# A change to a kernel

A Trainium2 kernel in raw Bass. Each change is traced through the code before it is run; then its result is given, and at the end why.

## The inputs

From the reference program:

~~~python
D_MODEL = 1024
BATCH = 1
SEQ = 256
DEPTH = 2
EPS = 1e-6
ROPE_THETA = 10000.0
MIX_WIDTH = 1024
RET_HEADS = 4
RET_HEAD_DIM = 128
RET_WIDTH = RET_HEADS * RET_HEAD_DIM
RET_CHUNK = 128
HGRN_HEADS = 4
HGRN_DK = 128
HGRN_DV = 128
HGRN_WIDTH = HGRN_HEADS * HGRN_DK
HGRN_CHUNK = 64
AB_IN = 4 * RET_WIDTH + 4 * HGRN_WIDTH
SB_HEADS = 4
SB_HEAD_DIM = 128
SB_WIDTH = SB_HEADS * SB_HEAD_DIM
DIFF_HEADS = 4
DIFF_QK_DIM = 64
DIFF_V_DIM = 128
DIFF_WIDTH = DIFF_HEADS * DIFF_V_DIM
CD_IN = 3 * SB_WIDTH + 3 * DIFF_WIDTH
Q_BLOCK = 128
N_GROUPS = 4
EXPERTS_PER_GROUP = 8
N_EXPERTS = N_GROUPS * EXPERTS_PER_GROUP
TOP_K = 2
EXPERT_FF = 512
ROW_BLOCK = 256
kernel_name = "hybrid_ret_hgrn2_stickbreak_diffattn_hiermoe"
F32 = jnp.float32
~~~

The reference program's inputs, by name, type and shape:

~~~text
x: float32 [1, 256, 1024]
positions: int32 [1, 256]
norm_mix: float32 [2, 1024]
norm_ffn: float32 [2, 1024]
w_in_ab: float32 [1, 1024, 4096]
w_out_ab: float32 [1, 1024, 1024]
ret_gnorm: float32 [1, 4, 128]
hgrn_lb_logits: float32 [3, 512]
hgrn_onorm: float32 [1, 4, 128]
w_in_cd: float32 [1, 1024, 3072]
w_out_cd: float32 [1, 1024, 1024]
diff_qnorm: float32 [1, 64]
diff_knorm: float32 [1, 64]
diff_lam_q1: float32 [1, 64]
diff_lam_k1: float32 [1, 64]
diff_lam_q2: float32 [1, 64]
diff_lam_k2: float32 [1, 64]
diff_subln: float32 [1, 128]
router_group_w: float32 [2, 1024, 4]
router_group_b: float32 [2, 4]
router_expert_w: float32 [2, 1024, 32]
router_expert_b: float32 [2, 32]
w_gate: float32 [2, 32, 1024, 512]
w_up: float32 [2, 32, 1024, 512]
w_down: float32 [2, 32, 512, 1024]
~~~

## The kernel

This version passes the check below. Parts that the changes do not touch are left out, as marked.

~~~python
from contextlib import ExitStack
import math
import numpy as np
import concourse.bass as bass
from concourse import mybir
ALU = mybir.AluOpType
ACT = mybir.ActivationFunctionType
F32 = mybir.dt.float32
I32 = mybir.dt.int32
AX = mybir.AxisListType.X
P = 128
SEQ = 256
D = 1024
LOG_EXP = "natural_log_exp_and_others"
TC = SEQ // P
KC = D // P
# ... lines 17 to 21 left out
NSUB = SEQ // SUB
# ... lines 23 to 25 left out
N_EXPERTS = N_GROUPS * PER_GROUP
# ... lines 27 to 31 left out
OVER_ROUNDS = SEQ // SLOTS - 1
FIRST_CONSTS = P + 96
KEPT_CONSTS = FIRST_CONSTS + 2 * P + SEQ + 32 + N_EXPERTS
# ... lines 35 to 39 left out
UNITS_IN = (8, 6)
# ... lines 41 to 58 left out
TRI = 384
# ... lines 60 to 62 left out
def shape_constants():
    p = np.arange(P)[:, None]
    f128, f256 = np.arange(P)[None, :], np.arange(SEQ)[None, :]
# ... lines 66 to 71 left out
    parts["ones"] = np.ones((P, SEQ))
# ... lines 73 to 96 left out
def build(nc, t, where, const_width, stop_after=4):
    with ExitStack() as ctx:
# ... lines 99 to 104 left out
        consts = sb("consts", [P, KEPT_CONSTS])
# ... lines 106 to 111 left out
        psum = ctx.enter_context(nc.psum_tensor("psum", [P, 8, 512], F32))
# ... lines 113 to 121 left out
        hT = part("last", KC * SEQ, "p (c t) -> p c t", c=KC)
        gain = part("last", D)
        def const(name):
            a, b = where[name]
            if b <= KEPT_CONSTS:
                return consts[:, a:b]
            tables, start = (masks0, KEPT_CONSTS) if b <= LAYER1_CONSTS else (masks1, LAYER1_CONSTS)
            return tables[:, a - start:b - start]
        ident, before, from_on = const("ident"), const("before"), const("from_on")
# ... lines 131 to 148 left out
        LAYER1_CONSTS = where["strict"][0]
        masks0 = part("mix", LAYER1_CONSTS - KEPT_CONSTS)
# ... lines 151 to 161 left out
        masks1 = part("mix1", const_width - LAYER1_CONSTS)
# ... lines 163 to 166 left out
        y_sb = sb("y_sb", [P, D])[:, :]
        near_k = by_head(y_sb)
        rt = sb("rt", [P, 512])[:, :]
        rank = sb("rank", [P, TC, N_EXPERTS + TILE])[:, :, :]
        wtab = sb("wtab", [P, TC, N_EXPERTS + TILE])[:, :, :]
        picked = sb("picked", [P, TC, N_EXPERTS])[:, :, :]
        xT = mixed[:, 0, :].rearrange("p (c s) -> p c s", c=KC)
        act_h = mixed[:, 1, 0:FF].rearrange("p (c s) -> p c s", c=FC)
        actT = mixed[:, 1, FF:2 * FF].rearrange("p (c s) -> p c s", c=FC)
        rw = sb("rw", [P, 2, KC, 36])
        rb = sb("rb", [P, 2, 36])
        gcol = sb("gcol", [P, 2, KC])
        lbt = sb("lbt", [P, 3, HEADS])
        lbw = sb("lbw", [P, 4, HEADS])
        dg = sb("dg", [P, 2, 64])
        dlam = sb("dlam", [P, 4, 64])
        subln = sb("subln", [P, HD])
        over_i = sb("over_i", [P, 2], I32)
        names = ["small_landed", "x_landed", "first_landed", "pos_landed", "lb_landed", "masks_landed", "consts_landed", "gain_landed", "gain_used", "unit_used", "stored",
                 "act_turn", "dve_turn", "rope_args", "rope_ready", "pos_ready",
                 "squares", "normed", "h_turned", "hT_ready", "lb_in", "lb_exp",
                 "f_sig", "f_ready", "f_log", "cum_ready", "q_sig", "mid_in", "mid_exp", "level_in", "level_exp", "near_ready",
                 "levels_ready", "scores_done", "st_ready", "pv_done", "sq_out", "out_used",
                 "roped", "turned", "turned_sb", "val_ready", "gate_sig", "gated", "mix_turned", "mixT_ready",
                 "out_first", "added", "finished", "finished_first",
                 "stick_abs", "stick_log", "stick_l", "stick_r", "stick_arg", "stick_a",
                 "diff_in", "diff_max", "diff_exp", "diff_a", "diff_turned", "diff_aT", "lam_dot", "lam_exp",
                 "logits_done", "group_max", "group_exp", "top_diff", "top_exp", "picked_ready", "ranks_done",
                 "route_ready", "norm_sq", "root_in", "root_out", "router_ready", "x_turned", "xT_first", "xT_second"]
        S = {n: sem(n) for n in names}
        proj_used = [sem(f"proj_used{i}") for i in range(2)]
        unit_landed = [sem(f"unit_landed{i}") for i in range(RING + WIDE)]
        over_landed = {(l, i): sem(f"over{l}_landed{i}") for l in range(2) for i in range(OVER_BUFFERS)}
        MOE_NAMES = ["sel_ready", "gathered", "xT_ready", "sig_ready", "act_ready",
                     "turned", "actT_ready", "y_ready", "spread_done", "round_done", "added",
                     "turn", "used"]
        M = {l: {n: sem(f"moe{l}_{n}") for n in MOE_NAMES} for l in range(2)}
# ... lines 204 to 206 left out
        for l in range(2):
            in_turn += [(l, n, p) for n, p in enumerate(PLACES_IN[l] + PLACES_OUT)]
            in_turn += [(l, UNITS_IN[l] + UNITS_OUT + u, PLACES_MOE[u % len(PLACES_MOE)]) for u in range(n_moe)]
        def unit_base(layer):
            return layer * (UNITS_IN[0] + UNITS_OUT + n_moe)
        def moe_base(layer):
            return unit_base(layer) + UNITS_IN[layer] + UNITS_OUT
# ... lines 214 to 217 left out
        def expert_unit(layer, u):
            return UNITS_IN[layer] + UNITS_OUT + u
# ... lines 220 to 239 left out
        def wait_projected(eng, n):
            eng.wait_ge(S["unit_used"], n if n <= UNITS_IN[0] else unit_base(1) + n - UNITS_IN[0])
# ... lines 242 to 246 left out
        def _(sp):
            w_in = (t["w_in_ab"], t["w_in_cd"])
            w_out = (t["w_out_ab"], t["w_out_cd"])
            def load_unit(layer, n, dst_cols, src):
                if unit_free(layer, n):
                    sp.wait_ge(S["unit_used"], unit_free(layer, n))
                sp.dma_start(dst_cols(slot(layer, n)), src).then_inc(unit_landed[unit_place(layer, n)], 16)
# ... lines 254 to 263 left out
                    load_unit(layer, expert_unit(layer, u), lambda s: s, src)
            def group_source(layer, quad, j):
                w, rows = (("w_gate", KC), ("w_up", KC), ("w_down", FC))[j // 2]
                part_ = slice((j % 2) * (rows // 2), (j % 2 + 1) * (rows // 2))
                src = t[w][layer, bass.ds(quad * TILE, TILE)].rearrange("e (p c) n -> p e c n", c=rows)[:, :, part_, :]
                return src.rearrange("p e c n -> p e (c n)")
            sp.dma_start(x[:, :, :], t["x"].rearrange("b (c p) d -> p (b c) d", p=P)).then_inc(S["x_landed"], 16)
            sp.dma_start(consts[:, 0:FIRST_CONSTS], t["consts"][:, 0:FIRST_CONSTS]).then_inc(S["first_landed"], 16)
            sp.dma_start(gain[:, :], t["norm_mix"][0:1, :].broadcast_to([P, D])).then_inc(S["gain_landed"], 16)
            def load_in(layer, n):
                b = BLOCKS[layer][n]
                src = w_in[layer][0].rearrange("(p c) n -> p c n", c=KC)[:, :, b * 512:(b + 1) * 512]
                load_unit(layer, n, lambda s: s.rearrange("p (c n) -> p c n", c=KC), src)
            load_in(0, 0)
            with nc.allow_non_contiguous_dma("small tables"):
                sp.dma_start(pos_i[:, :], t["positions"].rearrange("b (c p) -> p (b c)", p=P)).then_inc(S["pos_landed"], 16)
# ... lines 280 to 285 stand in the diff
                    (retg[:, 1, :], t["hgrn_onorm"].rearrange("a h d -> a (h d)").broadcast_to([P, GROUP_W])),
                    (dg[:, 0, :], t["diff_qnorm"].broadcast_to([P, 64])),
                    (dg[:, 1, :], t["diff_knorm"].broadcast_to([P, 64])),
                    (dlam[:, 0, :], t["diff_lam_q1"].broadcast_to([P, 64])),
                    (dlam[:, 1, :], t["diff_lam_k1"].broadcast_to([P, 64])),
                    (dlam[:, 2, :], t["diff_lam_q2"].broadcast_to([P, 64])),
                    (dlam[:, 3, :], t["diff_lam_k2"].broadcast_to([P, 64])),
                    (subln[:, :], t["diff_subln"].broadcast_to([P, HD])),
                ]
                for l in range(2):
                    small_loads.append((gcol[:, l, :], t["norm_ffn"][l].rearrange("(c p) -> p c", p=P)))
                    small_loads.append((rw[:, l, :, 0:4], t["router_group_w"][l].rearrange("(c p) n -> p c n", p=P)))
                    small_loads.append((rw[:, l, :, 4:36], t["router_expert_w"][l].rearrange("(c p) n -> p c n", p=P)))
                    small_loads.append((rb[:, l, 0:4], t["router_group_b"][l:l + 1, :].broadcast_to([P, 4])))
                    small_loads.append((rb[:, l, 4:36], t["router_expert_b"][l:l + 1, :].broadcast_to([P, 32])))
                for dst, src in small_loads:
                    sp.dma_start(dst, src).then_inc(S["small_landed"], 16)
# ... lines 303 to 309 stand in the diff
                    sp.dma_start(masks1, t["consts"][:, LAYER1_CONSTS:]).then_inc(S["masks_landed"], 16)
                sp.wait_ge(S["gain_used"], 2 * layer + 1)
                sp.dma_start(gain[:, :], t["norm_ffn"][layer:layer + 1, :].broadcast_to([P, D])).then_inc(S["gain_landed"], 16)
                for n in range(UNITS_OUT):
                    src = w_out[layer][0, 512 * n:512 * (n + 1), :].rearrange("(c p) n -> p c n", p=P)
                    load_unit(layer, UNITS_IN[layer] + n, lambda s: s.rearrange("p (c n) -> p c n", c=4), src)
                mb = moe_base(layer)
                for u in range(4):
                    load_expert_unit(layer, u)
                sp.wait_ge(S["gated"], 2 * (layer + 1))
                for u in range(4, 10):
                    load_expert_unit(layer, u)
                sp.wait_ge(S["logits_done"], layer + 1)
                sp.wait_ge(S["normed"], TC * (2 * layer + 2))
                for u in range(10, n_moe):
                    load_expert_unit(layer, u)
                sp.wait_ge(S["route_ready"], layer + 1)
                count = sp.value_load(over_i[0:1, layer:layer + 1], min_val=0, max_val=SEQ)
                with sp.If(count > SLOTS):
                    sp.wait_ge(S["unit_used"], mb + n_moe)
                    m = M[layer]
                    def over_group(n, quad, j):
                        if not (isinstance(n, int) and n == 0 and j < OVER_BUFFERS):
                            sp.wait_ge(m["used"], n * GROUPS + (j + 1 - OVER_BUFFERS))
                        sp.dma_start(group_buffer(j % OVER_BUFFERS), group_source(layer, quad, j)).then_inc(
# ... lines 335 to 337 left out
                    with sp.Fori(1, QUADS) as i:
                        for j in range(GROUPS):
                            over_group(i, i, j)
                    with sp.Fori(1, OVER_ROUNDS) as r:
                        with sp.Fori(0, QUADS) as i:
                            for j in range(GROUPS):
                                over_group(r * QUADS + i, i, j)
                    sp.wait_ge(m["used"], OVER_ROUNDS * QUADS * GROUPS)
                with sp.Else():
                    sp.nop()
                if layer == 0:
                    sp.wait_ge(S["gain_used"], 2)
                    sp.wait_ge(S["unit_used"], last_use(0, RING + WIDE - 1))
                    sp.dma_start(gain[:, :], t["norm_mix"][1:2, :].broadcast_to([P, D])).then_inc(S["gain_landed"], 16)
            sp.wait_ge(S["finished"], 1)
            sp.dma_start(t["out"].rearrange("b (c p) d -> p (b c) d", p=P), x[:, :, :]).then_inc(S["stored"], 16)
            sp.wait_ge(S["stored"], 16)
        ACC, GATE, UP, YB = 0, 4, 5, 6
        def wait_matrices(eng, layer, rnd, i, matrices):
            if isinstance(rnd, int):
                eng.wait_ge(S["unit_used"], i * PER_QUAD + (moe_base(layer) + matrices * TILE))
            else:
                eng.wait_ge(M[layer]["used"], (rnd - 1) * (QUADS * GROUPS) + i * GROUPS + 2 * matrices)
        def start_sums(pe, layer, rnd):
            pe.wait_ge(M[layer]["y_ready"], 2 * (rnd * (QUADS + 1) + 1))
            for b in range(4):
                pe.matmul(psum[:, ACC + b, :], spread[:, 0, :], y_sb[:, 0:512], start=True, stop=False,
                          skip_group_check=True)
        def moe_pe(pe, layer, over, rnd):
# ... lines 367 to 369 left out
            def gather(chunks=KC):
                for c in range(chunks):
                    for tc in range(TC):
                        mm = pe.matmul(psum[:, YB + c // 4, (c % 4) * P:(c % 4 + 1) * P], h[:, tc, c, :],
                                       sel[:, tc, :], start=tc == 0, stop=tc == TC - 1)
                mm.then_inc(m["gathered"], 1)
            def spread_back():
                for tc in range(TC):
                    for n in range(2):
                        mm = pe.matmul(psum[:, ACC + 2 * tc + n, :], spread[:, tc, :],
                                       y_sb[:, 512 * n:512 * (n + 1)], start=False, stop=False,
                                       skip_group_check=True)
                mm.then_inc(m["spread_done"], 1)
            def over_matrix(i, matrix, out, inp, rows, width):
                for j in range(2):
# ... lines 385 to 388 left out
                    for k in range(rows // 2):
                        c = j * (rows // 2) + k
                        for n in range(width // 512):
                            for e in range(TILE):
                                slots = slice(e * SLOTS, (e + 1) * SLOTS)
                                mm = pe.matmul(psum[slots, out + n, :], inp[:, c, slots], w[:, e, k, 512 * n:512 * (n + 1)],
                                               start=c == 0, stop=c == rows - 1)
                    mm.then_inc(m["used"], 1)
            def matrix(i, matrix, out, inp, rows, width):
# ... lines 398 to 402 left out
                for c in range(rows):
                    if quartered and c % per == 0:
                        wait_unit(pe, layer, units[c // per])
                    for n in range(width // 512):
                        for e in range(TILE):
# ... lines 408 to 411 left out
                            mm = pe.matmul(psum[slots, out + n, :], inp[:, c, slots],
                                           slot(layer, unit)[:, at + 512 * n:at + 512 * (n + 1)],
                                           start=c == 0, stop=c == rows - 1)
                            if not quartered and c == rows - 1 and n == width // 512 - 1:
                                mm.then_inc(S["unit_used"], 1)
                    if quartered and (c + 1) % per == 0:
                        mm.then_inc(S["unit_used"], 1)
# ... lines 419 to 425 left out
            def quad(i, last=False):
# ... lines 427 to 436 left out
                for tc in range(TC):
                    mm = pe.transpose(psum[:, UP, tc * P:(tc + 1) * P], selw[:, tc, :], ident)
                mm.then_inc(m["turned"], 1)
# ... lines 440 to 450 left out
        def moe_act(act, layer, over, rnd):
            m = M[layer]
            n17, n16 = rnd * (QUADS + 1), rnd * QUADS
            def keep_gathered():
                nc.scalar.copy(xT, psum[:, YB:YB + 2, :].rearrange("p b (c s) -> p (b c) s", s=P)).then_inc(m["xT_ready"], 1)
            act.wait_ge(m["gathered"], n17 + 1)
            keep_gathered()
            with act.Fori(0, QUADS) as i:
# ... lines 459 to 463 left out
                nc.scalar.copy(actT, psum[:, GATE, :].rearrange("p (c s) -> p c s", c=FC))
                nc.scalar.copy(spread, psum[:, UP, 0:TC * P].rearrange("p (c s) -> p c s", c=TC)).then_inc(m["actT_ready"], 1)
                wait_matrices(act, layer, rnd, i, 3)
                nc.scalar.copy(y_sb[:, 0:512], psum[:, YB, :]).then_inc(m["y_ready"], 1)
        def clear_outputs(layer):
            nc.vector.memset(y_sb, 0.0).then_inc(M[layer]["y_ready"], 1)
            nc.vector.memset(flat(spread), 0.0).then_inc(M[layer]["y_ready"], 1)
        def moe_dve(dve, layer, over, rnd, after_one_hots=None):
# ... lines 472 to 494 left out
            with dve.Fori(0, QUADS) as i:
# ... lines 496 to 507 left out
                nc.vector.tensor_copy(y_sb[:, 512:1024], psum[:, YB + 1, :]).then_inc(m["y_ready"], 1)
# ... lines 509 to 541 left out
        def norm_apply(dve, n):
            dve.wait_ge(S["gain_landed"], 16 * (n + 1))
# ... lines 544 to 548 left out
            dve.wait_ge(S["normed"], TC * (n + 1))
            nc.vector.memset(small[:, 4:5], 0.0).then_inc(S["gain_used"], 1)
        def turn_h(pe, n):
            for tc in range(TC):
                pe.wait_ge(S["normed"], TC * n + tc + 1)
                for c in range(KC):
                    mm = pe.transpose(psum[:, c // 2, (c % 2) * SEQ + tc * P:(c % 2) * SEQ + (tc + 1) * P], h[:, tc, c, :], ident)
            mm.then_inc(S["h_turned"], 1)
        def turn_x(pe, layer):
            for tc in range(TC):
                pe.wait_ge(S["added"], TC * layer + tc + 1)
                for c in range(KC):
                    mm = pe.transpose(psum[:, 2 * tc + c // 4, (c % 4) * P:(c % 4 + 1) * P], x[:, tc, c * P:(c + 1) * P], ident)
                mm.then_inc(S["x_turned"], 1)
        def keep_xT(tc, copy):
            return copy(hT[:, :, tc * P:(tc + 1) * P], psum[:, 2 * tc:2 * tc + 2, :].rearrange("p b (c t) -> p (b c) t", t=P))
# ... lines 565 to 575 stand in the diff
        @block.tensor
        def _(pe):
            def project(layer, n, meanwhile=()):
                g = (0, UNITS_IN[0])[layer] + n
                wait_unit(pe, layer, n)
                if g >= 2:
                    pe.wait_ge(proj_used[g % 2], g // 2)
                w = slot(layer, n).rearrange("p (c n) -> p c n", c=KC)
                banks = proj(g)
                if BLOCKS[layer][n] in TURNED[layer]:
                    for m in range(HEADS):
                        for c in range(KC):
                            mm = pe.matmul(banks[:, m // 2, (m % 2) * SEQ:(m % 2 + 1) * SEQ],
                                           w[:, c, m * P:(m + 1) * P], hT[:, c, :], start=c == 0, stop=c == KC - 1)
                else:
                    for tc in range(TC):
                        for c in range(KC):
                            mm = pe.matmul(banks[:, tc, :], hT[:, c, tc * P:(tc + 1) * P], w[:, c, :],
                                           start=c == 0, stop=c == KC - 1)
                            quarter = (tc * KC + c + 1) // (KC // 2)
                            if (c + 1) % (KC // 2) == 0 and quarter <= len(meanwhile):
                                meanwhile[quarter - 1]()
                mm.then_inc(S["unit_used"], 1)
            def causal(bank, q, k):
                pe.matmul(psum[:, bank, 0:SEQ], k[:, 0:P], q, start=True, stop=True)
                return pe.matmul(psum[:, bank, SEQ:TRI], k[:, P:SEQ], q[:, P:SEQ], start=True, stop=True)
            def attend(bank, hd, s, v):
                cols = slice(hd * HD, (hd + 1) * HD)
                pe.matmul(psum[:, bank, cols], s[:, 0:P], v[:, 0, cols], start=True, stop=True)
                pe.matmul(psum[:, bank + 1, cols], s[:, P:SEQ], v[:, 0, cols], start=True, stop=False)
                mm = pe.matmul(psum[:, bank + 1, cols], s[:, SEQ:TRI], v[:, 1, cols], start=False, stop=True)
                mm.then_inc(S["pv_done"], 1)
            def turn_roped(col):
                for hd in range(HEADS):
                    for tc in range(TC):
# ... lines 611 to 631 stand in the diff
            def route_and_experts(layer):
                turn_x(pe, layer)
                pe.wait_ge(S["router_ready"], 2)
                for tc in range(TC):
                    pe.wait_ge(S[("xT_first", "xT_second")[tc]], layer + 1)
                    for c in range(KC):
                        mm = pe.matmul(psum[:, 4, tc * 36:(tc + 1) * 36], hT[:, c, tc * P:(tc + 1) * P],
                                       rw[:, layer, c, :], start=c == 0, stop=c == KC - 1)
                mm.then_inc(S["logits_done"], 1)
                start_sums(pe, layer, 0)
                pe.wait_ge(S["picked_ready"], layer + 1)
                both = picked.rearrange("p c e -> p (c e)")
                pe.matmul(psum[:, 5, 0:64], before, both, start=True, stop=False, skip_group_check=True)
                mm = pe.matmul(psum[:, 5, 32:64], ones[:, 0:P], picked[:, 0, :], start=False, stop=True, skip_group_check=True)
                mm.then_inc(S["ranks_done"], 1)
                pe.matmul(psum[:, 4, 0:32], ones[:, 0:P], picked[:, 0, :], start=True, stop=False)
                mm = pe.matmul(psum[:, 4, 0:32], ones[:, 0:P], picked[:, 1, :], start=False, stop=True)
                mm.then_inc(S["ranks_done"], 1)
                moe_pe(pe, layer, 0, 0)
                with pe.If(pe.value_load(over_i[0:1, layer:layer + 1], min_val=0, max_val=SEQ) > SLOTS):
# ... lines 652 to 655 left out
            pe.wait_ge(S["first_landed"], 16)
# ... lines 657 to 665 left out
            def scores_hgrn(hd):
                pe.wait_ge(S["near_ready"], 1)
                bank = next_scores()
                def at(t):
                    return t if t < P else t + SEQ - P
                for lo in range(0, SEQ, P):
# ... lines 672 to 674 left out
                for width, x_level in reversed(list(zip(LEVELS, levels))):
                    for lo in range(0, SEQ, 2 * width):
                        mid = lo + width
                        cols = at(mid) if width < P else P
                        mm = pe.matmul(psum[lo % P:lo % P + width, bank, cols:cols + width], x_level[:, hd, lo:mid],
                                       x_level[:, hd, mid:mid + width], start=True, stop=True, skip_group_check=True)
                mm.then_inc(S["scores_done"], 1)
# ... lines 682 to 684 left out
            for n in range(4):
                project(0, n)
# ... lines 687 to 689 left out
            project(0, 4)
# ... lines 691 to 693 left out
            turn_roped(GROUP_W)
            project(0, 5)
            scores_hgrn(2)
            pe.wait_ge(S["turned_sb"], 2)
            pe.wait_ge(S["val_ready"], 1)
            scores_ret(0)
            scores_ret(1)
            for hd in range(HEADS):
                pe.wait_ge(S["st_ready"], 3 + hd + 1)
                attend(6, hd, st[:, hd % 2, :], val)
                if hd + 2 < HEADS:
                    scores_ret(hd + 2)
            scores_hgrn(3)
            project(0, 6)
            pe.wait_ge(S["val_ready"], 2)
# ... lines 709 to 715 stand in the diff
            turn_h(pe, 2)
            pe.wait_ge(S["hT_ready"], 4)
            def stick_scores(hd):
                if hd >= 1:
                    pe.wait_ge(S["stick_abs"], hd)
                else:
                    pe.wait_ge(S["turned_sb"], 4)
                causal(4, qT[:, hd, :], kT[:, hd, :]).then_inc(S["scores_done"], 1)
            def stick_sums(hd):
                pe.wait_ge(S["stick_l"], hd + 1)
                if hd >= 1:
                    pe.wait_ge(S["stick_arg"], hd)
                pe.matmul(psum[:, 5, 0:SEQ], from_on, sbl[:, 0:SEQ], start=True, stop=False, skip_group_check=True)
                pe.matmul(psum[:, 5, P:SEQ], ones[:, 0:P], sbl[:, SEQ:TRI], start=False, stop=True, skip_group_check=True)
                mm = pe.matmul(psum[:, 5, SEQ:TRI], from_on, sbl[:, SEQ:TRI], start=True, stop=True, skip_group_check=True)
                mm.then_inc(S["stick_r"], 1)
            def diff_scores(hd):
                if hd >= 1:
                    pe.wait_ge(S["diff_in"], hd)
                for part_ in range(2):
                    rows = slice(64 * part_, 64 * part_ + 64)
                    pe.matmul(psum[:, 6 + part_, 0:P], q2T[rows, hd, 0:P], k2T[rows, hd, 0:P], start=True, stop=True)
                    mm = pe.matmul(psum[:, 6 + part_, P:TRI], q2T[rows, hd, P:SEQ], k2T[rows, hd, :], start=True, stop=True)
                mm.then_inc(S["scores_done"], 1)
            def diff_turn(hd):
# ... lines 741 to 745 left out
                pe.transpose(psum[:, hd % 2, P:SEQ], a[:, P:SEQ], ident)
                pe.transpose(psum[:, hd % 2, SEQ:TRI], a[:, SEQ:TRI], ident).then_inc(S["diff_turned"], 1)
            project(1, 0)
            project(1, 1)
            stick_scores(0)
            project(1, 2)
            stick_sums(0)
            stick_scores(1)
            project(1, 3)
# ... lines 755 to 758 left out
            project(1, 4)
# ... lines 760 to 768 left out
                diff_scores(1)
            def turn_and_score(hd):
                pe.wait_ge(proj_used[0], 7)
                diff_turn(hd)
                diff_scores(hd + 2)
            def diff_attend(hd):
                pe.wait_ge(S["diff_aT"], hd + 1)
                attend(2, hd, st[:, hd % 2, :], val2)
            project(1, 5, (last_stick_sums, lambda: turn_and_score(0), lambda: turn_and_score(1)))
            pe.wait_ge(proj_used[1], 7)
            diff_attend(0)
            diff_attend(1)
            pe.wait_ge(S["val_ready"], 4)
            pe.wait_ge(S["stick_a"], HEADS)
            for hd in range(HEADS):
                attend(4, hd, sta[:, hd, :], val)
# ... lines 785 to 790 stand in the diff
        def _(act):
            turn = InTurn(act, S["act_turn"])
            def take_over_rounds(layer):
                with act.If(act.value_load(over_i[0:1, layer:layer + 1], min_val=0, max_val=SEQ) > SLOTS):
                    with act.Fori(0, OVER_ROUNDS) as r:
                        moe_act(act, layer, 1, r + 1)
                with act.Else():
                    act.nop()
            def keep_turned(dst, n):
                act.wait_ge(S["turned"], n)
                nc.scalar.copy(dst.rearrange("p (b a) t -> p b (a t)", b=2), psum[:, 6:8, :]).then_inc(S["turned_sb"], 1)
# ... lines 802 to 810 stand in the diff
                keep_xT(0, nc.scalar.copy).then_inc(S["xT_first"], 1)
                square(act, 2 * layer + 1, 1)
                take_root(act, turn)
            def route(layer):
                act.wait_ge(S["group_max"], layer + 1)
                nc.scalar.activation(rt[:, 0:8], rt[:, 0:8], ACT.Exp).then_inc(S["group_exp"], 1)
                act.wait_ge(S["top_diff"], layer + 1)
                nc.scalar.activation(rt[:, 8:10], rt[:, 8:10], ACT.Exp).then_inc(S["top_exp"], 1)
                nc.scalar.preload_act_table(ACT.Sigmoid)
            def keep_values(dst, g, ready):
                wait_projected(act, g + 1)
                nc.scalar.copy(flat(dst), flat(proj(g))).then_inc(S["val_ready"], 1)
                act.wait_ge(S["val_ready"], ready)
                nc.scalar.copy(small[0:1, 61:62], small[0:1, 60:61]).then_inc(proj_used[g % 2], 1)
            nc.scalar.preload_act_table_set(LOG_EXP)
            act.wait_ge(S["x_landed"], 16)
# ... lines 827 to 838 left out
            turn(nc.scalar.copy(small[0:1, 60:61], small[0:1, 0:1]))
            nc.scalar.copy(small[0:1, 61:62], small[0:1, 60:61]).then_inc(proj_used[0], 1)
# ... lines 841 to 846 left out
            for i, x_level in enumerate(levels):
                act.wait_ge(S["level_in"], i + 1)
                nc.scalar.activation(flat(x_level), flat(x_level), ACT.Exp).then_inc(S["level_exp"], 1)
            wait_projected(act, 2)
            nc.scalar.activation(flat(q2T), flat(proj(1)), ACT.Sigmoid).then_inc(S["q_sig"], 1)
            nc.scalar.preload_act_table_set(LOG_EXP)
            keep_turned(qT, 1)
            keep_values(val, 4, 1)
            keep_turned(kT, 2)
            keep_values(val2, 5, 2)
            act.wait_ge(S["pv_done"], HEADS)
            nc.scalar.activation(tmp, flat(psum[:, 6:8, :]), ACT.Square).then_inc(S["sq_out"], 1)
            take_root(act, turn)
            wait_projected(act, 7)
            nc.scalar.activation(flat(kT), flat(proj(6)), ACT.Sigmoid).then_inc(S["gate_sig"], 1)
            nc.scalar.preload_act_table_set(LOG_EXP)
# ... lines 863 to 868 stand in the diff
            route(0)
            moe_act(act, 0, 0, 0)
            take_over_rounds(0)
            nc.scalar.preload_act_table_set(LOG_EXP)
            act.wait_ge(S["finished_first"], 1)
            norm_act(act, 2)
            take_root(act, turn)
            hT_half(2)
            act.wait_ge(S["lam_dot"], 1)
            nc.scalar.activation(small[:, 40:42], small[:, 40:42], ACT.Exp).then_inc(S["lam_exp"], 1)
            for n in range(2):
                wait_projected(act, 9 + n)
                nc.scalar.copy((qT, kT)[n].rearrange("p h t -> p (h t)"), flat(proj(8 + n))).then_inc(S["turned_sb"], 1)
                act.wait_ge(S["turned_sb"], 3 + n)
                nc.scalar.copy(small[0:1, 61:62], small[0:1, 60:61]).then_inc(proj_used[n], 1)
            def stick_softplus(hd):
# ... lines 885 to 905 left out
            def diff_keep(hd):
                act.wait_ge(S["diff_turned"], hd + 1)
                nc.scalar.copy(st[:, hd % 2, :], psum[:, hd % 2, 0:TRI]).then_inc(S["diff_aT"], 1)
# ... lines 909 to 918 left out
            stick_exp(2)
            keep_values(val2, 12, 3)
            stick_softplus(3)
            keep_turned(k2T, 4)
            diff_exp(0)
            stick_exp(3)
            diff_exp(1)
            diff_keep(0)
            diff_exp(2)
            diff_keep(1)
            keep_values(val, 13, 4)
            diff_exp(3)
            for hd in range(2, HEADS):
                act.wait_ge(S["pv_done"], 2 * HEADS + hd - 1)
                diff_keep(hd)
# ... lines 934 to 939 stand in the diff
            take_over_rounds(1)
        @block.gpsimd
        def _(pool):
            for layer in range(2):
                pool.wait_ge(S["gain_landed"], 16 * (2 * layer + 2))
                for tc in range(TC):
                    pool.wait_ge(S["added"], 2 * layer + tc + 1)
                    nc.gpsimd.tensor_tensor(
                        h[:, tc].rearrange("p c q -> p q c"), x[:, tc, :].rearrange("p (q c) -> p q c", c=KC),
                        gain[:, :].rearrange("p (q c) -> p q c", c=KC), ALU.mult).then_inc(S["normed"], 1)
                pool.wait_ge(S["normed"], TC * (2 * layer + 2))
                nc.gpsimd.memset(small[:, 62 + layer:63 + layer], 0.0).then_inc(S["gain_used"], 1)
        @block.vector
        def _(dve):
            turn = InTurn(dve, S["dve_turn"])
# ... lines 955 to 958 left out
            def finish_mixer(layer):
                dve.wait_ge(S["mix_turned"], 2 * layer + 2)
                keep_mixT(1, V.tensor_copy).then_inc(S["mixT_ready"], 1)
                for tc in range(TC):
                    if tc == 0:
                        dve.wait_ge(S["out_first"], layer + 1)
                    else:
                        dve.wait_ge(S["unit_used"], moe_base(layer))
                    V.tensor_tensor(x[:, tc, :], x[:, tc, :], flat(psum[:, 4 + 2 * tc:6 + 2 * tc, :]),
                                    ALU.add).then_inc(S["added"], 1)
                dve.wait_ge(S["added"], 2 * layer + 2)
                dve.wait_ge(S["x_turned"], TC * layer + 2)
                keep_xT(1, V.tensor_copy).then_inc(S["xT_second"], 1)
                norm_root(dve, turn, 2 * layer + 1)
            def rope_by_head(src, dst, width, cols, t1, t2):
                half = width // 2
                n = GROUP_W // width
                x1, x2 = src[:, :, :, 0:half], src[:, :, :, half:width]
                for_all = lambda tab: tab[:, :, cols].unsqueeze(2).broadcast_to([P, TC, n, half])
# ... lines 978 to 980 left out
                turn(V.tensor_tensor(dst[:, :, :, 0:half], t1, t2, ALU.subtract))
                turn(V.tensor_tensor(t1, x2, c, ALU.mult))
                turn(V.tensor_tensor(t2, x1, s, ALU.mult))
                return V.tensor_tensor(dst[:, :, :, half:width], t1, t2, ALU.add)
# ... lines 985 to 1072 left out
            def take_over_rounds(layer):
                with dve.If(dve.value_load(over_i[0:1, layer:layer + 1], min_val=0, max_val=SEQ) > SLOTS):
# ... lines 1075 to 1081 left out
            dve.wait_ge(S["x_landed"], 16)
            norm_root(dve, turn, 0)
            norm_apply(dve, 0)
            dve.wait_ge(S["first_landed"], 16)
            dve.wait_ge(S["pos_landed"], 16)
# ... lines 1087 to 1095 left out
            dve.wait_ge(S["lb_landed"], 16)
# ... lines 1097 to 1099 left out
            and_wait(dve, V.tensor_tensor(lbt[:, :, :], lbt[:, :, :], lb4.unsqueeze(1).broadcast_to([P, 3, HEADS]), ALU.subtract),
                     S["lb_in"], 1)
            dve.wait_ge(S["lb_exp"], 1)
            turn(V.tensor_tensor(lb4, lbt[:, 0, :], lbt[:, 1, :], ALU.add))
            turn(V.tensor_tensor(lb4, lb4, lbt[:, 2, :], ALU.add))
            turn(V.reciprocal(lb4, lb4))
            turn(V.tensor_tensor(lbw[:, 0, :], lbt[:, 0, :], lb4, ALU.mult))
            turn(V.tensor_scalar(lbw[:, 1, :], lbw[:, 0, :], -1.0, 1.0, ALU.mult, ALU.add))
            dve.wait_ge(S["rope_ready"], 1)
            turn(V.tensor_tensor(cos_t, cos_t, cos_t, ALU.mult))
            turn(V.tensor_scalar(cos_t, cos_t, -2.0, 1.0, ALU.mult, ALU.add))
            dve.wait_ge(S["f_sig"], 1)
            for hd in range(HEADS):
                cols = slice(hd * SEQ, (hd + 1) * SEQ)
                V.tensor_scalar(tmp[:, cols], tmp[:, cols], lbw[:, 1, hd:hd + 1], lbw[:, 0, hd:hd + 1], ALU.mult, ALU.add)
                r = V.tensor_scalar(k2T[:, hd, :], cumf[:, hd, :], lbw[:, 1, hd:hd + 1], None, ALU.mult)
# ... lines 1116 to 1122 stand in the diff
            sub = flat(cumf).rearrange("p (i s) -> p i s", s=SUB)
            V.tensor_tensor(tmp.rearrange("p (i s) -> p i s", s=SUB), sub,
                            sub[:, :, SUB // 2 - 1].unsqueeze(2).broadcast_to([P, HEADS * NSUB, SUB]),
                            ALU.subtract).then_inc(S["mid_in"], 1)
            def sides(a, width):
                v = flat(a).rearrange("p (i b s) -> p i b s", b=2, s=width)
                return v[:, :, 0, :], v[:, :, 1, :]
            for width, x_level in zip(LEVELS, levels):
                keys, queries = sides(cumf, width)
                key_part, query_part = sides(x_level, width)
                border = keys[:, :, width - 1].unsqueeze(2).broadcast_to([P, HEADS * SEQ // (2 * width), width])
                V.tensor_tensor(key_part, border, keys, ALU.subtract)
                V.tensor_tensor(query_part, queries, border, ALU.subtract).then_inc(S["level_in"], 1)
            dve.wait_ge(S["q_sig"], 1)
            and_wait(dve, V.tensor_tensor(flat(q2T), flat(proj(1)), flat(q2T), ALU.mult), proj_used[1], 1)
            dve.wait_ge(S["mid_exp"], 1)
# ... lines 1139 to 1145 left out
            def rope_ret(g, col):
# ... lines 1147 to 1150 left out
                V.memset(small[:, 4:5], 0.0).then_inc(proj_used[g % 2], 1)
# ... lines 1152 to 1154 left out
            def silu_gate(g, dst):
                dve.wait_ge(S["gate_sig"], g - 5)
                and_wait(dve, V.tensor_tensor(dst, flat(proj(g)), dst, ALU.mult), proj_used[g % 2], 4)
            def gated_norm(which, bank, col):
                dve.wait_ge(S["sq_out"], which + 1)
                r = inverse_rms(tmp.rearrange("p (n d) -> p n d", d=HD), 20 + 8 * which, 8, HD)
                out = mixed[:, :, col:col + GROUP_W]
                o = heads(psum[:, bank:bank + 2, :])
                and_wait(dve, V.tensor_tensor(heads(out), o, r.rearrange("p (c h) -> p c h", c=TC).unsqueeze(3)
                                              .broadcast_to([P, TC, HEADS, HD]), ALU.mult), S["out_used"], which + 1)
                g = retg[:, which, :].unsqueeze(1).broadcast_to([P, TC, GROUP_W])
                turn(V.tensor_tensor(out, out, g, ALU.mult))
            def gate_it(which, gate, col):
                out = mixed[:, :, col:col + GROUP_W]
                V.tensor_tensor(out, out, gate.rearrange("p h t -> p (h t)").rearrange("p (c n) -> p c n", c=TC),
# ... lines 1170 to 1175 stand in the diff
            mask(2, st2[:, 2, :], const("causal_scale"))
            for hd in range(HEADS):
                if hd >= 2:
                    dve.wait_ge(S["pv_done"], hd - 1)
                mask(3 + hd, st[:, hd % 2, :], decay(hd))
            mask(7, st2[:, 3, :], const("causal_scale"))
            dve.wait_ge(S["small_landed"], 16 * N_SMALL)
            for l in range(2):
                V.tensor_tensor(rw[:, l], rw[:, l], gcol[:, l, :].unsqueeze(2).broadcast_to([P, KC, 36]),
                                ALU.mult).then_inc(S["router_ready"], 1)
            gated_norm(0, 6, 0)
            silu_gate(6, flat(kT))
            gate_it(0, kT, 0)
            gated_norm(1, 4, GROUP_W)
            silu_gate(7, flat(qT))
            gate_it(1, qT, GROUP_W)
            finish_mixer(0)
# ... lines 1193 to 1212 left out
            def stick_l(hd):
                dve.wait_ge(S["masks_landed"], 16)
# ... lines 1215 to 1222 left out
            def qk_norm_rope(n):
# ... lines 1224 to 1228 left out
                and_wait(dve, V.tensor_tensor(y, by(proj(g)), r.rearrange("p (c n) -> p c n", c=TC).unsqueeze(3)
                                              .broadcast_to([P, TC, 8, 64]), ALU.mult), proj_used[g % 2], 6)
# ... lines 1231 to 1272 left out
            for hd in range(HEADS):
# ... lines 1274 to 1276 left out
                if hd == 2:
                    dve.wait_ge(S["pv_done"], 3 * HEADS + 2)
                    V.tensor_copy(mixed[:, :, 0:GROUP_W], psum[:, 4:6, :]).then_inc(S["gated"], 1)
# ... lines 1280 to 1289 left out
            r.then_inc(S["gated"], 1)
            finish_mixer(1)
# ... lines 1292 to 1300 left out
def kernel(**inputs):
# ... lines 1302 to 1304 left out
    consts, where = shape_constants()
    arrays = {f"in_{n}": np.ascontiguousarray(inputs[n]) for n in PARAMS}
    arrays["in_consts"] = consts
    t = {n[3:]: nc.dram_tensor(n, a.shape, mybir.dt.from_np(a.dtype), kind="ExternalInput").ap()
         for n, a in arrays.items()}
    t["out"] = nc.dram_tensor("out", (1, SEQ, D), F32, kind="ExternalOutput").ap()
    build(nc, t, where, consts.shape[1])
    r = run_bass_kernel_spmd(nc, [arrays], core_ids=[0])
    return r.results[0]["out"]
~~~

## The check

Each version is built for the chip and then run in the instruction-level simulator with its race detector on. The run must end, and the outputs must be finite and agree with the reference within bounds. A version can fail by a data race, a semaphore race, a deadlock, NaN or inf, wrong values, a read of memory that it has not written, or a refusal by the build. The simulator fills memory that was never written with NaN and refuses most reads of bytes that still belong to an earlier tile. The race detector takes semaphore waits and drains, with what follows from them, as order. Queue order serves between TensorE's matmuls and transposes, except in the row-tile case below; on another engine it does not order a compute instruction's write after an earlier compute instruction's read, whatever the distance. It also counts as data races, when nothing orders them, two engines on one PSUM bank and 32-partition quadrant, reads included; two matmuls from different row tiles of one tiling mode into one bank and quadrant; and two Pool instructions in which different Q7 cores both read or both write the same 16 partitions, the cores being counted from each operand's start partition. A wait on an engine's compute instruction covers its earlier compute instructions. Most reads of SBUF or PSUM bytes last written under another tensor's name are refused, padding included.

## Change 1, to the kernel above

~~~diff
--- before.py
+++ after.py
@@ -280,6 +280,8 @@
                 sp.dma_start(lbt[:, :, :], t["hgrn_lb_logits"].rearrange("r (h p) -> p r h", p=P)).then_inc(S["lb_landed"], 16)
                 load_in(0, 1)
                 sp.dma_start(consts[:, FIRST_CONSTS:], t["consts"][:, FIRST_CONSTS:KEPT_CONSTS]).then_inc(S["consts_landed"], 16)
+                load_in(0, 2)
+                load_in(0, 3)
                 sp.dma_start(masks0, t["consts"][:, KEPT_CONSTS:LAYER1_CONSTS]).then_inc(S["consts_landed"], 16)
                 small_loads = [
                     (retg[:, 0, :], t["ret_gnorm"].rearrange("a h d -> a (h d)").broadcast_to([P, GROUP_W])),
@@ -303,7 +305,7 @@
             assert len(small_loads) == N_SMALL
             for layer in range(2):
                 base = unit_base(layer)
-                for n in range(2 if layer == 0 else 0, UNITS_IN[layer]):
+                for n in range(4 if layer == 0 else 0, UNITS_IN[layer]):
                     load_in(layer, n)
                 if layer == 1:
                     sp.wait_ge(S["finished_first"], 1)
@@ -565,11 +567,13 @@
         def turn_mixed(pe, half):
             for tc in range(TC):
                 for c in range(4):
-                    mm = pe.transpose(psum[:, c // 2, (c % 2) * SEQ + tc * P:(c % 2) * SEQ + (tc + 1) * P],
+                    mm = pe.transpose(psum[:, 2 * half + c // 2, (c % 2) * SEQ + tc * P:(c % 2) * SEQ + (tc + 1) * P],
                                       mixed[:, tc, (4 * half + c) * P:(4 * half + c + 1) * P], ident)
             mm.then_inc(S["mix_turned"], 1)
+        def mixT(half):
+            return hT[:, 4:8, :] if half else y_sb.rearrange("p (c t) -> p c t", c=4)
         def keep_mixT(half, copy):
-            return copy(hT[:, 4 * half:4 * half + 4, :].rearrange("p (b c) t -> p b (c t)", b=2), psum[:, 0:2, :])
+            return copy(mixT(half).rearrange("p (b c) t -> p b (c t)", b=2), psum[:, 2 * half:2 * half + 2, :])
         def keep_hT(half, copy):
             return copy(hT[:, 4 * half:4 * half + 4, :].rearrange("p (b c) t -> p b (c t)", b=2),
                         psum[:, 2 * half:2 * half + 2, :])
@@ -611,21 +615,23 @@
                         mm = pe.transpose(psum[:, 6 + hd // 2, (hd % 2) * SEQ + tc * P:(hd % 2) * SEQ + (tc + 1) * P],
                                           mixed[:, tc, col + hd * HD:col + (hd + 1) * HD], ident)
                 mm.then_inc(S["turned"], 1)
+            def turn_half(layer, half):
+                pe.wait_ge(S["gated"], 2 * layer + half + 1)
+                pe.wait_ge(proj_used[half], (4, 7)[layer])
+                turn_mixed(pe, half)
             def project_out(layer):
                 for half in range(2):
-                    pe.wait_ge(S["gated"], 2 * layer + half + 1)
-                    if half == 0:
-                        pe.wait_ge(proj_used[0], (4, 7)[layer])
-                    turn_mixed(pe, half)
                     pe.wait_ge(S["mixT_ready"], 2 * layer + half + 1)
                     wait_unit(pe, layer, UNITS_IN[layer] + half)
                     w = slot(layer, UNITS_IN[layer] + half).rearrange("p (c n) -> p c n", c=4)
                     for tc in range(TC):
                         for c in range(4):
                             for n in range(2):
-                                mm = pe.matmul(psum[:, 4 + 2 * tc + n, :], hT[:, 4 * half + c, tc * P:(tc + 1) * P],
+                                mm = pe.matmul(psum[:, 4 + 2 * tc + n, :], mixT(half)[:, c, tc * P:(tc + 1) * P],
                                                w[:, c, 512 * n:512 * (n + 1)], start=half == 0 and c == 0,
                                                stop=half == 1 and c == 3)
+                        if half == 0 and tc == 0:
+                            turn_half(layer, 1)
                         if half == 1 and tc == 0:
                             mm.then_inc(S["out_first"], 1)
                     mm.then_inc(S["unit_used"], 1)
@@ -709,7 +715,7 @@
             pe.wait_ge(S["st_ready"], 2 * HEADS)
             for hd in range(HEADS):
                 attend(4, hd, st2[:, hd, :], val2)
-            project(0, 7)
+            project(0, 7, (lambda: None, lambda: turn_half(0, 0)))
             pe.wait_ge(S["out_used"], 2)
             project_out(0)
             route_and_experts(0)
@@ -785,6 +791,7 @@
             for hd in range(2, HEADS):
                 diff_turn(hd)
                 diff_attend(hd)
+            turn_half(1, 0)
             project_out(1)
             route_and_experts(1)
         @block.scalar
@@ -802,9 +809,10 @@
             def hT_half(n):
                 act.wait_ge(S["h_turned"], n // 2 + 1)
                 keep_hT(0, nc.scalar.copy).then_inc(S["hT_ready"], 1)
-            def finish_mixer(layer):
+            def keep_first_half(layer):
                 act.wait_ge(S["mix_turned"], 2 * layer + 1)
                 keep_mixT(0, nc.scalar.copy).then_inc(S["mixT_ready"], 1)
+            def finish_mixer(layer):
                 nc.scalar.preload_act_table_set(LOG_EXP)
                 square(act, 2 * layer + 1, 0)
                 act.wait_ge(S["x_turned"], TC * layer + 1)
@@ -863,6 +871,7 @@
             act.wait_ge(S["pv_done"], 2 * HEADS)
             nc.scalar.activation(tmp, flat(psum[:, 4:6, :]), ACT.Square).then_inc(S["sq_out"], 1)
             take_root(act, turn)
+            keep_first_half(0)
             wait_projected(act, 8)
             nc.scalar.activation(flat(qT), flat(proj(7)), ACT.Sigmoid).then_inc(S["gate_sig"], 1)
             finish_mixer(0)
@@ -934,6 +943,7 @@
             act.wait_ge(S["pv_done"], 4 * HEADS)
             nc.scalar.activation(tmp1, flat(psum[:, 2:4, :]), ACT.Square).then_inc(S["sq_out"], 1)
             take_root(act, turn)
+            keep_first_half(1)
             finish_mixer(1)
             route(1)
             moe_act(act, 1, 0, 0)
@@ -1116,7 +1126,7 @@
             turn(r)
             and_wait(dve, V.tensor_scalar(tmp, tmp, F_FLOOR, None, ALU.max), S["f_ready"], 1)
             dve.wait_ge(S["f_log"], 1)
-            dve.wait_ge(S["consts_landed"], 32)
+            dve.wait_ge(S["consts_landed"], 16)
             for hd in range(HEADS):
                 r = V.tensor_tensor_scan(cumf[:, hd, :], ones, tmp[:, hd * SEQ:(hd + 1) * SEQ], 0.0, ALU.mult, ALU.add)
             and_wait(dve, r, S["cum_ready"], 1)
@@ -1170,6 +1180,7 @@
                                 ALU.mult).then_inc(S["gated"], 1)
             decay = lambda hd: const("decay")[:, hd * TRI:(hd + 1) * TRI]
             rope_ret(2, 0)
+            dve.wait_ge(S["consts_landed"], 32)
             mask(0, st2[:, 0, :], const("causal_scale"))
             rope_ret(3, GROUP_W)
             mask(1, st2[:, 1, :], const("causal_scale"))
~~~

### Trace

1. Hunks in order.
- SP loads: `load_in(0, 2)` and `load_in(0, 3)` now stand between the two `consts_landed` DMAs (kept consts first, `masks0` second). The later loop starts at 4.
- `turn_mixed`: half 1 goes to PSUM banks 2-3 instead of 0-1. `mixT(0)` is `y_sb`, `mixT(1)` is `hT[:, 4:8, :]`, and `keep_mixT` follows.
- `turn_half` gathers the waits on `gated` and `proj_used[half]`. `project_out` calls it for half 1 after half 0, tc 0.
- `project(0, 7, ...)` runs `turn_half(0, 0)` at its second quarter, and `turn_half(1, 0)` stands before `project_out(1)`.
- ACT: `keep_first_half` is split off `finish_mixer` and placed earlier in layer 0.
- DVE: the wait before the scan becomes `consts_landed` 16, and a wait for 32 comes before `mask(0, ...)`.

2. Unit loads. Units 0 to 3 are now loaded up front and the loop does 4 to 7, so each of the eight is loaded once, in unchanged order. Units 0 to 3 each use their own `unit_landed` place. `unit_free` is in left-out lines, so whether units 2 and 3 wait on `unit_used` is not visible. That matters only for step 3.

3. Does a `consts_landed` wait for 16 mean that the first table has landed? Two DMAs increment this semaphore by 16 each: `consts[:, FIRST_CONSTS:]` and `masks0`. Between them SP has only two `load_in` calls. Those wait at most on `unit_used`, and such a wait would follow PE's projections. The first projection needs `hT` and its weights; printed lines show no wait on the first consts DMA there. No SP line waits on `consts_landed` itself. So both DMAs can be in flight together.

4. The values. The first DMA reaches all partitions, so it may post sixteen +1s from sixteen engines. The second posts another sixteen. A value of 16 may be 15 from the first and 1 from the second. The Trainium skill's DMA page states that engines finish independently, that completion is not FIFO per issuing engine, and that two DMAs in flight sharing one semaphore let a wait on the earlier count pass early. It asks for one semaphore per in-flight transfer. The before version waited only for the full 32, which no mixture could meet early.

5. Does another wait order it? The scan is `V.tensor_tensor_scan(cumf[:, hd, :], ones, tmp[...])`. `ones` is among the consts; `where` is in left-out lines, but the wait for the remaining consts stands directly before this scan. Earlier DVE waits are `x_landed`, `first_landed`, `pos_landed`, `lb_landed`, `rope_ready`, `f_sig`, `f_log`. None of the printed ones covers the first consts DMA. The other printed DMA counters keep clear of this: `gain_landed` loads are separated by `gain_used` waits, and `small_landed` is waited at its full `16 * N_SMALL`. The wait for 16 can be met by different increments, and the data it guards is not ordered by it.

6. Wait for 32: is any `masks0` read ahead of it? `mask(0, ...)`, the first printed mask use, follows the new wait on the same DVE stream. `rope_ret(2, 0)` precedes it; its left-out lines are not guessed at. At 32 all data of both DMAs has landed, so that use is sound.

7. `turn_half(0, 0)` inside `project(0, 7)`. Can the engines wait in a circle? PE waits for `gated` 1 and `proj_used[0]` 4. DVE supplies both from `silu_gate(6)` and `gate_it(0, ...)`, which need ACT's Sigmoid of unit 6, issued before `keep_first_half(0)`. ACT then waits for `mix_turned` 1, which PE gives during unit 7, and only then for unit 7. DVE's `gated_norm(1)` needs `sq_out` 2 and the root, also ahead of `keep_first_half(0)`. No cycle. `meanwhile` runs only in the unturned branch; `gate_it` reads unit 7's gate by token, matching that branch.

8. Banks in layer 0. Unit 7 is odd and the first half writes banks 0-1; the alternation of `proj(g)` is in a left-out line, but `proj_used[half]` pairs half 0 with even units and half 1 with odd ones. `turn_half(0, 1)` waits for `proj_used[1]` 4, that is units 1, 3, 5 and 7 read. The transposes stand between tc 0 and tc 1 of half 0, on banks 2-3, while the sums occupy 4-7, so no `start` clears an open group.

9. Does `y_sb` still hold something live? `near_k` aliases it and `scores_hgrn(3)` reads it on PE before `project(0, 6)`. ACT writes `y_sb` after `mix_turned` 1, which covers these earlier PE reads. In layer 1 the spread matmuls of layer 0 precede the turn on PE likewise. DVE's layer 0 writes to `y_sb` were consumed by PE behind `y_ready`. The call of `clear_outputs` is left out; only a call issued after `unit_used` of `project_out` would be visibly safe, so nothing is concluded from it.

10. `mixT_ready` has two writers, ACT then DVE. DVE waits for `mix_turned` 2 (layer 0), and PE issues that turn after waiting for `mixT_ready` 1. The order is fixed. `hT[:, 4:8]` is written after `mix_turned` 2, which covers all reads by unit 7.

11. Layer 1. Banks 0-1 held `diff_turn` results; `diff_attend(3)` waits for `diff_aT` 4 before `turn_half(1, 0)`. Banks 2-3 hold the diff sums; `gated` 4 follows DVE's use, which follows ACT's `sq_out`. ACT's `keep_first_half(1)` waits for `mix_turned` 3, which does not depend on it. That closes.

12. Ranking. The moved turns and new `y_sb` operand hold on the printed lines. The one fault is the wait for `consts_landed` 16 while a second DMA can add to the same semaphore. It is met early, at the scan, and does not depend on data. A stale or NaN `ones` could follow on an unlucky schedule, but the ambiguous wait itself stands on every schedule in which nothing orders the two DMAs. The forecast is a semaphore race.

Verdict before the run: it fails with a semaphore race (chance of passing: 14 in 100).

### Result

The version failed with a semaphore race.

~~~text
SemaphoreRace: DVE (I-4781) waits for semaphore $106 consts_landed >= 16, which can be met by SP (I-59) (incremented it to 16) and also by SP (I-62) (incremented it to 32): on hardware the wait may pass after either.
~~~

## Trying a fix

Step 3 of the trace, with steps 4 and 5, found this: DVE (I-4781) is the scan's wait for `consts_landed` 16, SP (I-59) the kept-consts DMA, SP (I-62) the `masks0` DMA. A repair must order `masks0` after the first count is full; an SP wait keeps the totals 16 and 32.

~~~diff
--- before.py
+++ after.py
@@ -283,4 +283,5 @@
                 load_in(0, 2)
                 load_in(0, 3)
+                sp.wait_ge(S["consts_landed"], 16)
                 sp.dma_start(masks0, t["consts"][:, KEPT_CONSTS:LAYER1_CONSTS]).then_inc(S["consts_landed"], 16)
                 small_loads = [
~~~

The `masks0` increment now follows the full first 16, so the DVE wait for 16 can only be met by the kept consts. SP waits only on its own earlier DMA, so no circle arises, and no semaphore is added. Units 2 and 3 are still issued ahead. What remains is a fault that the race hid: a left-out use of `masks0` before the wait for 32, or a left-out access to `y_sb`. The printed lines show neither. Chance of passing: 80 in 100.

The patched version passed the check.

The run confirms that the race is gone and shows no second fault; the patched version was not run on a chip. The cure is real but adds more order than needed. "A repair must order `masks0` after the first count is full" is too strong: a semaphore of its own for `masks0`, waited for at `mask(0, ...)`, would also serve. Given up is the overlap of the kept-consts DMA with `masks0` and SP's later loads.

## Why change 1 failed

On a semaphore shared by several DMAs, a wait for a partial count is safe from an increment that it did not count only if that increment is ordered after the wait, or after the increments that the wait counted. The message and the Trainium skill's DMA page bear this out: two DMAs in flight on one semaphore let a wait on the lower count pass before the first has fully landed. Before the change the wait was for 32, the sum of both.

A run on a chip could give wrong values: the page reports stale partitions measured from this pattern on trn2. Here that is not run; the scan could read `ones` before all of it has landed.

The trace in hindsight. Steps 3 to 5 decided it, and they hold on the fault: two increments of 16, no SP wait for the first between them, and a wait for 16 that engine completions of both DMAs can fill. Step 4's 15 + 1 example agrees with the DMA page.

Step 5's list of earlier DVE waits is incomplete: it leaves out `gain_landed`, `normed`, `lb_exp` and the `and_wait` calls on `lb_in` and `f_ready`, and on the printed lines none of these covers the consts DMA either. Step 2's statement that units 0 to 3 each use their own `unit_landed` place rests on left-out lines. Step 9's "only" is too strict: `out_first` is raised by a matmul of half 1, after every read of `mixT(0)` in PE's order, so a `clear_outputs` call behind that wait would be safe for these reads too.

Step 2 left `unit_free` open, step 5 the `where` table, step 6 the left-out lines of `rope_ret`, step 8 the alternation of `proj(g)`, step 9 the `clear_outputs` call. The patched version keeps the moved turns and the `y_sb` operand unchanged and passed, so the check found no fault in what steps 6 to 11 examine. Whatever `unit_free` gives for units 2 and 3, it did not order the two DMAs, as the message shows.

To carry over. When a wait on a semaphore shared by several DMAs asks for only a part of the full sum, check that each DMA it does not count is issued only after the counted ones are known to have landed, or after the wait itself; otherwise the partial count names no particular DMA.
